# A change to a kernel

A Trainium2 kernel in raw Bass. Each change is traced through the code before it is run; then its result is given, and at the end why.

## The inputs

From the reference program:

~~~python
D_MODEL = 1024
BATCH = 1
SEQ = 512
DEPTH = 1
CTX_LEN = 256
GRID_W = 64
ATTN_HEADS = 8
ATTN_KV_HEADS = 2
ATTN_GROUP = ATTN_HEADS // ATTN_KV_HEADS
HEAD_DIM = 128
ROPE_AXIS_DIM = HEAD_DIM // 2
ROPE_THETA = 10000.0
Q_BLOCK = 128
GDN_HEADS = 8
GDN_DK = 128
GDN_DV = 128
GDN_CHUNK = 64
SHORT_CONV = 3
D_FF = 2816
FFN_CONV = 3
NORM_EPS = 1e-6
ATTN_Q_W = ATTN_HEADS * HEAD_DIM
ATTN_KV_W = ATTN_KV_HEADS * HEAD_DIM
GDN_QK_W = GDN_HEADS * GDN_DK
GDN_V_W = GDN_HEADS * GDN_DV
GDN_CONV_W = 2 * GDN_QK_W + GDN_V_W
IN_SPLITS = (ATTN_KV_W, ATTN_KV_W, GDN_CONV_W, 2 * GDN_HEADS, 2 * GDN_HEADS, ATTN_Q_W, GDN_V_W, 2 * D_MODEL)
CTX_COLS = 2 * ATTN_KV_W + GDN_CONV_W + 4 * GDN_HEADS
IN_COLS = CTX_COLS + ATTN_Q_W + GDN_V_W + 2 * D_MODEL
DEPTH_2 = 2
CHUNK = 64
D_MIX = D_MODEL
POOL_WIDTH = D_MIX // 4
DIFF_WIDTH = D_MIX // 2
GLA_WIDTH = D_MIX // 4
POOL_WINDOWS = (2, 4, 8, 16)
POOL_GROUPS = len(POOL_WINDOWS)
POOL_GDIM = POOL_WIDTH // POOL_GROUPS
EPS = 1e-6
def setup_inputs(seed=0):
    out = dict(first_inputs(seed))
    for name, value in second_inputs(seed + 1).items():
        if name != "x":
            out[name + "_2"] = value
    return out
def setup_inputs(seed=0):
    import zlib
    import numpy as np
    out = dict(_drawn_inputs(seed))
    spreads = {}
    factors = {'q_norm_w': 8.0,
     'k_norm_w': 8.0,
     'gdn_norm_w': 5.855,
     'ffn_conv_b': 4.752,
     'diff_lq2_2': 5.708,
     'gla_b_gate_2': 3.51,
     'gla_norm_g_2': 3.23}
    for name, (base, spread) in spreads.items():
        noise = np.random.default_rng([zlib.crc32(name.encode()), seed]).standard_normal(out[name].shape)
        drawn = base * np.exp(spread * noise) if base else spread * noise
        out[name] = jnp.asarray(drawn.astype(out[name].dtype))
    for name, factor in factors.items():
        out[name] = (out[name] * factor).astype(out[name].dtype)
    return out
~~~

## The kernel

This version passes the check below. Parts that the changes do not touch are left out, as marked.

~~~python
from contextlib import ExitStack
import concourse.bass as bass
import numpy as np
from concourse import mybir
F32 = mybir.dt.float32
F32R = mybir.dt.float32r
ALU = mybir.AluOpType
ACT = mybir.ActivationFunctionType
AX_X = mybir.AxisListType.X
P = 128
D = 1024
KD = D // P
# ... lines 13 to 32 left out
RING = 4
# ... lines 34 to 39 left out
    at = 0
# ... lines 41 to 50 left out
    at = 0
# ... lines 52 to 58 left out
NTAB = _table_columns()
# ... lines 60 to 100 left out
class Signal:
# ... lines 102 to 106 left out
    def dma(self):
        self.total += 16
        return self.sem, 16
    def at(self, n):
        return self.sem, self.base + n
def build(nc, t_vecs, t_mats, t_tabs, t_rope, t_x, t_w, out):
    with ExitStack() as top:
        signals = {}
        def sig(name):
            if name not in signals:
                signals[name] = Signal(top.enter_context(nc.semaphore(name)))
            return signals[name]
# ... lines 119 to 132 left out
        ring = sb(top, "ring", RING, UNIT)
        w_hi, w_lo = sbr(top, "w_hi", 2, UNIT), sbr(top, "w_lo", 2, UNIT)
        vecs = sb(top, "vecs", NVEC)
        tabs = sb(top, "tabs", NTAB)
# ... lines 137 to 140 left out
        def tab(name, i=0, n=P):
            return tabs[:, TAB[name] + i:TAB[name] + i + n]
# ... lines 143 to 156 left out
        loaded = [top.enter_context(nc.semaphore(f"unit_loaded{s}")) for s in range(RING)]
        unit_used, hi_ok, lo_ok = sig("unit_used"), sig("w_hi_made"), sig("w_lo_made")
        at = {"issued": 0, "used": 0, "hi": 0, "lo": 0}
        def stream_weights(sp, n_stage):
            at["stage_end"] = unit_used.base + max(n_stage, 1)
            last = min(at["used"] + n_stage + RING, len(units))
            for n in range(at["issued"], last):
                m = n - RING
                if m >= 0 and whole[m]:
                    sp.wait_ge(unit_used.sem, m + 1)
                elif m >= 0:
                    sp.wait_ge(lo_ok.sem, n_split[m] + 1)
                w = units[n]
                sp.dma_start(ring[:, n % RING, 0:w.shape[1]], w).then_inc(loaded[n % RING], 16)
            at["issued"] = last
        def ready_to_split(which, j):
            at[which] = max(at[which], unit_used.base)
            while at[which] <= min(unit_used.base + j, at["stage_end"]) and at[which] < len(units) and not whole[at[which]]:
                n = at[which]
                at[which] += 1
                yield n, n_split[n] % 2, units[n].shape[1]
        def split_hi(act, j):
            for n, slot, width in ready_to_split("hi", j):
                act.wait_ge(loaded[n % RING], 16 * (n // RING + 1))
                if n >= 2:
                    act.wait_ge(unit_used.sem, n - 1)
                nc.scalar.copy(w_hi[:, slot, 0:width], ring[:, n % RING, 0:width]).then_inc(*hi_ok.one())
        def split_lo(dve, j):
            for n, slot, width in ready_to_split("lo", j):
                dve.wait_ge(hi_ok.sem, n_split[n] + 1)
                if n >= 2:
                    dve.wait_ge(unit_used.sem, n - 1)
                nc.vector.tensor_tensor(w_lo[:, slot, 0:width], ring[:, n % RING, 0:width],
                                        as_f32(w_hi[:, slot, 0:width]), ALU.subtract).then_inc(*lo_ok.one())
        def unit(pe):
            n = at["used"]
            at["used"] += 1
            if whole[n]:
                pe.wait_ge(loaded[n % RING], 16 * (n // RING + 1))
                return ring[:, n % RING, :]
            pe.wait_ge(lo_ok.sem, n_split[n] + 1)
            return w_hi[:, n_split[n] % 2, :], w_lo[:, n_split[n] % 2, :]
        def pair(n):
            return ps[:, 2 * (n % 4):2 * (n % 4) + 2, :].rearrange("p b n -> p (b n)")
        def product(pe, w, src, dst, n_tok, k0=0, nk=KD, start=True, stop=True):
            for k in range(nk):
                for wi, xi in ((0, 0), (0, 1), (1, 0)):
                    for a, b in ((0, min(n_tok, LAT)), (LAT, n_tok)):
                        if a < b:
                            mm = nc.tensor.matmul(dst[:, a:b], w[wi][:, k * P:(k + 1) * P],
                                                  src[xi][:, k0 + k, a:b], start=start and k == wi == xi == 0,
                                                  stop=stop and k == nk - 1 and wi == 1)
            return mm
        def product_tok(pe, w, src, dst_of, n_tiles, cols, k0=0, nk=KD, start=True, stop=True):
            for t in range(n_tiles):
                for k in range(nk):
                    for xi, wi in ((0, 0), (0, 1), (1, 0)):
                        mm = nc.tensor.matmul(dst_of(t), src[xi][:, k0 + k, t * P:(t + 1) * P],
                                              w[wi][:, k * cols:(k + 1) * cols],
                                              start=start and k == wi == xi == 0,
                                              stop=stop and k == nk - 1 and xi == 1)
            return mm
        def mod_rows(pe, half, dst):
            cv = cs[:].rearrange("p (k v) -> p k v", v=2)
            w = unit(pe)
            for k in range(4):
                mm = nc.tensor.matmul(dst, cv[:, 4 * half + k, :], w[:, k * 2 * P:(k + 1) * 2 * P],
                                      start=half == 0 and k == 0, stop=half == 1 and k == 3)
            mm.then_inc(*unit_used.one())
        def mod_columns(g, rows, bank, turned):
            for c in range(2):
                j = 2 * g + c
                mm = nc.tensor.transpose(ps[:, bank, 2 * j:2 * j + 2], rows[:, c * P:(c + 1) * P], ident[0:2, 0:2])
            mm.then_inc(*turned.one())
        def mod_bias(dve, a, b, bank, mod_b):
            nc.vector.tensor_tensor(mod[:, a:b, :], ps[:, bank, 2 * a:2 * b].rearrange("p (j v) -> p j v", v=2),
                                    vec("b_mod", a, b - a).unsqueeze(2).to_broadcast([P, b - a, 2]),
                                    ALU.add).then_inc(*mod_b.one())
            dve.wait_ge(*mod_b.at(1))
            c = KD if a == 0 else 4 * KD
            nc.vector.tensor_scalar(mod[:, c:c + KD, :], mod[:, c:c + KD, :], 1.0, None,
                                    ALU.add).then_inc(*mod_b.one())
        norm_in = [sig(f"norm_in{k}") for k in range(KD)]
        def stage_modulation(x, scratch, sq_scratch):
            sq_ok, sum_ok = sig("norm_sq"), sig("norm_sum")
            sq = sq_scratch[:].rearrange("p h n -> p (h n)")[:, 0:2 * TOK].rearrange("p (b n) -> p b n", b=2)
            landed, silu_c, mod_b = sig("inputs_landed"), sig("silu_c"), sig("mod_b")
            rows_ok, turned = sig("mod_rows"), sig("mod_turned")
            rows = scratch[0:2, :, 0:2 * P]
            with nc.Block() as block:
                @block.sync
                def _(sp):
                    sp.dma_start(vecs[:], t_vecs).then_inc(*landed.dma())
                    for n in range(MOD_FIRST + RING):
# ... lines 251 to 264 stand in the diff
                            act.wait_ge(*sum_ok.at(k - 1))
                        nc.scalar.activation(sq[:, k % 2, :], x[:, k, :], ACT.Square).then_inc(*sq_ok.one())
                    act.wait_ge(*landed.at(32))
                @block.tensor
                def _(pe):
                    pe.wait_ge(*silu_c.at(1))
                    for g in range(MOD_FIRST // 2):
                        if g > 1:
# ... lines 273 to 280 stand in the diff
                                    mm = nc.tensor.matmul(pair(2)[:, a:b], ones, sq[:, k % 2, a:b],
                                                          start=k == 0, stop=k == KD - 1)
                                mm.then_inc(*sum_ok.one())
                    for g in range(MOD_FIRST // 2):
                        pe.wait_ge(*rows_ok.at(g + 1))
                        mod_columns(g, rows[:, g], 0, turned)
                @block.vector
                def _(dve):
                    for g in range(MOD_FIRST // 2):
                        dve.wait_ge(*unit_used.at(2 * g + 2))
                        nc.vector.tensor_copy(rows[:, g], ps[0:2, 1 + g % 2, 0:2 * P]).then_inc(*rows_ok.one())
                    dve.wait_ge(*turned.at(MOD_FIRST // 2))
                    mod_bias(dve, 0, MOD_FIRST, 0, mod_b)
            stage_end()
        def norm_steps(ctx, src, dst, n_tok, scale_of, shift_of=None, summed=False):
            sq_ok, sum_ok, root_ok, rstd_ok = (sig("norm_sq"), sig("norm_sum"), sig("norm_root"),
                                               sig("norm_rstd"))
            scaled, high, low = sig("norm_scaled"), sig("norm_hi"), sig("norm_low")
            parts = [(0, LAT)] + ([(LAT, TOK)] if n_tok > LAT else [])
            np_ = len(parts)
            split = dst is not src
            sq = sb(ctx, "norm_sq_buf", 2, n_tok)
            root = sb(ctx, "norm_root_buf", n_tok)
            acc = pair(2)
            def norm_act(act):
                if not summed:
                    for k in range(KD):
                        if k > 1:
                            act.wait_ge(*sum_ok.at(k - 1))
                        nc.scalar.activation(sq[:, k % 2, :], src[:, k, 0:n_tok], ACT.Square).then_inc(*sq_ok.one())
                    act.wait_ge(*sum_ok.at(KD))
                nc.scalar.activation(root[:], acc[:, 0:n_tok], ACT.Sqrt, scale=1.0 / D,
                                     bias=tab("eps", 0, 1)).then_inc(*root_ok.one())
                split_hi(act, 1)
                if split:
                    for k in range(KD):
                        for p, (a, b) in enumerate(parts):
                            act.wait_ge(*scaled.at(np_ * k + p + 1))
                            x, y = sq[:, k % 2, a:b], dst[0][:, k, a:b]
                            if shift_of is None:
                                mm = nc.scalar.copy(y, x)
                            else:
                                mm = nc.scalar.activation(y, x, ACT.Identity, bias=shift_of(k, p))
                            mm.then_inc(*high.one())
            def norm_pe(pe):
                if not summed:
                    for k in range(KD):
                        pe.wait_ge(*sq_ok.at(k + 1))
                        for a, b in parts:
                            mm = nc.tensor.matmul(acc[:, a:b], ones, sq[:, k % 2, a:b],
                                                  start=k == 0, stop=k == KD - 1)
                        mm.then_inc(*sum_ok.one())
            def norm_dve(dve):
                def low_parts(k):
                    for p, (a, b) in enumerate(parts):
                        dve.wait_ge(*high.at(np_ * k + p + 1))
                        x, hi, lo = sq[:, k % 2, a:b], as_f32(dst[0][:, k, a:b]), dst[1][:, k, a:b]
                        if shift_of is None:
                            mm = nc.vector.tensor_tensor(lo, x, hi, ALU.subtract)
                        else:
                            mm = nc.vector.scalar_tensor_tensor(out=lo, in0=x, scalar=shift_of(k, p),
                                                                in1=hi, op0=ALU.add, op1=ALU.subtract)
                        mm.then_inc(*low.one())
                dve.wait_ge(*root_ok.at(1))
                nc.vector.reciprocal(root[:], root[:]).then_inc(*rstd_ok.one())
                split_lo(dve, 1)
                dve.wait_ge(*rstd_ok.at(1))
                for k in range(KD):
                    if split and k > 1:
                        dve.wait_ge(*low.at(np_ * (k - 1)))
                    for p, (a, b) in enumerate(parts):
                        y = sq[:, k % 2, a:b] if split else dst[:, k, a:b]
                        nc.vector.scalar_tensor_tensor(
                            out=y, in0=src[:, k, a:b], scalar=scale_of(k, p),
                            in1=root[:, a:b], op0=ALU.mult, op1=ALU.mult).then_inc(*scaled.one())
                    if split and k >= 1:
                        low_parts(k - 1)
                if split:
                    low_parts(KD - 1)
            return norm_act, norm_pe, norm_dve
        def product_of_norm(pe, w, src, dst):
# ... lines 362 to 367 left out
        def stage_norm(src, dst, n_tok, *args, store=None, **kwargs):
            scaled, stored = sig("norm_scaled"), sig("norm_stored")
            with ExitStack() as s:
                norm_act, norm_pe, norm_dve = norm_steps(s, src, dst, n_tok, *args, **kwargs)
                with nc.Block() as block:
                    @block.sync
                    def _(sp):
                        stream_weights(sp, 0)
                        if store is not None:
                            for k in range(KD):
                                sp.wait_ge(*scaled.at(k + 1))
                                sp.dma_start(store[k], dst[:, k, :]).then_inc(*stored.dma())
# ... lines 380 to 390 left out
        def stage_attn_inputs(h, norm, q, kk, vtok, spare):
# ... lines 392 to 398 left out
            with ExitStack() as s:
# ... lines 400 to 405 left out
                with nc.Block() as block:
                    @block.sync
                    def _(sp):
                        sp.dma_start(rope[:], t_rope).then_inc(*rope_in.dma())
# ... lines 410 to 504 left out
        def stage_attention(q, kk, vtok, pt, spill):
# ... lines 506 to 510 left out
            mod_b, rows_ok, turned = sig("mod_b"), sig("mod_rows"), sig("mod_turned")
# ... lines 512 to 514 left out
            with ExitStack() as s:
# ... lines 516 to 524 left out
                with nc.Block() as block:
                    @block.sync
                    def _(sp):
                        per = n_rest // HEADS
                        for h in range(HEADS):
                            stream_weights(sp, per * (h + 1))
                            sp.wait_ge(*o_ok.at(h + 1))
                            sp.dma_start(spill[h], o[:, h % 2, :]).then_inc(*spilled[h % 2].dma())
# ... lines 533 to 573 left out
                    def _(dve):
# ... lines 575 to 594 left out
                        mod_bias(dve, MOD_FIRST, 6 * KD, 7, mod_b)
# ... lines 596 to 620 left out
        def stage_gdn_inputs(h, q, kk, v, beta, log_a, spare, spill):
# ... lines 622 to 637 left out
            with ExitStack() as s:
# ... lines 639 to 642 left out
                with nc.Block() as block:
                    @block.sync
                    def _(sp):
                        stream_weights(sp, n_items + 1)
                        for k in range(KD):
                            sp.wait_ge(*whole_ok.at(k + 1))
                            sp.dma_start(spill[k], hw[:, k % 2, :]).then_inc(*spilled[k % 2].dma())
# ... lines 650 to 1080 left out
        def stage_gdn_out(h, o_tok, gdn, attn, y, mats, spill_h, spill_attn):
# ... lines 1082 to 1086 left out
            with ExitStack() as s:
# ... lines 1088 to 1091 left out
                with nc.Block() as block:
                    @block.sync
                    def _(sp):
                        for k in range(KD):
                            sp.dma_start(y[:, k, :], spill_h[k]).then_inc(*norm_in[k].dma())
                        for k in range(KD):
                            sp.wait_ge(*h_lo.at(k + 1))
                            sp.dma_start(y[:, k, :], spill_attn[k]).then_inc(*norm_in[k].dma())
                        stream_weights(sp, GH)
                        sp.dma_start(mats[:], t_mats).then_inc(*mats_in.dma())
# ... lines 1102 to 1127 left out
                    def _(act):
                        split_hi(act, 1)
                        for k in range(KD):
                            act.wait_ge(*norm_in[k].at(16))
# ... lines 1132 to 1135 left out
                        for n in range(GH):
# ... lines 1137 to 1143 left out
                            act.wait_ge(*norm_in[n].at(32))
# ... lines 1145 to 1230 left out
        def stage_project(src, x, nk, gain_of=None, load=None, sums=True):
# ... lines 1232 to 1235 left out
            with ExitStack() as s:
                sq = sb(s, "project_sq", 2, LAT)
                xs = src if given else (sbr(s, "src_hi_buf", nk, LAT), sbr(s, "src_lo_buf", nk, LAT))
                with nc.Block() as block:
                    @block.sync
                    def _(sp):
                        if load is not None:
                            for k in range(KD):
                                sp.dma_start(x[:, k, :], load[k][:, 0:LAT]).then_inc(*norm_in[k].dma())
# ... lines 1245 to 1290 left out
                    def _(dve):
# ... lines 1292 to 1297 left out
                        for n in range(KD):
                            if load is not None:
                                dve.wait_ge(*norm_in[n].at(16))
# ... lines 1301 to 1870 left out
        with ExitStack() as s:
# ... lines 1872 to 1889 left out
            with ExitStack() as s2:
# ... lines 1891 to 1898 left out
                stage_project(y, x, KD, gain_of=lambda n: mod[:, 2 * KD + n, 0:1], load=t_x)
# ... lines 1900 to 1942 left out
def kernel(**inputs):
# ... lines 1944 to 1949 left out
    def put(name, a, at=0):
# ... lines 1951 to 1977 left out
    tabs, rope = shape_tables()
# ... lines 1979 to 2029 left out
    build(nc, dram("vecs", vecs), dram("mats", mats), dram("tabs", tabs), dram("rope", rope),
# ... lines 2031 to 2034 left out
~~~

## The check

Each version is built for the chip and then run in the instruction-level simulator with its race detector on. The run must end, and the outputs must be finite and agree with the reference within bounds. A version can fail by a data race, a semaphore race, a deadlock, NaN or inf, wrong values, a read of memory that it has not written, or a refusal by the build. The simulator fills memory that was never written with NaN and refuses most reads of bytes that still belong to an earlier tile. The race detector takes semaphore waits and drains, with what follows from them, as order. Queue order serves between TensorE's matmuls and transposes, except in the row-tile case below; on another engine it does not order a compute instruction's write after an earlier compute instruction's read, whatever the distance. It also counts as data races, when nothing orders them, two engines on one PSUM bank and 32-partition quadrant, reads included; two matmuls from different row tiles of one tiling mode into one bank and quadrant; and two Pool instructions in which different Q7 cores both read or both write the same 16 partitions, the cores being counted from each operand's start partition. A wait on an engine's compute instruction covers its earlier compute instructions. Most reads of SBUF or PSUM bytes last written under another tensor's name are refused, padding included.

## Change 1, to the kernel above

~~~diff
--- before.py
+++ after.py
@@ -251,14 +251,16 @@
                         if n >= RING:
                             sp.wait_ge(*unit_used.at(n - RING + 1))
                         sp.dma_start(ring[:, n % RING, 0:units[n].shape[1]], units[n]).then_inc(loaded[n % RING], 16)
+                        if n == RING - 1:
+                            sp.dma_start(tabs[:], t_tabs).then_inc(*landed.dma())
+                        if 0 <= n - RING < KD:
+                            k = n - RING
+                            sp.dma_start(x[:, k, :], t_x[k]).then_inc(*norm_in[k].dma())
                     at["issued"] = MOD_FIRST + RING
                 @block.scalar
                 def _(act):
                     act.wait_ge(*landed.at(16))
                     nc.scalar.activation(cs[:], vec("c", 0, 16), ACT.Silu).then_inc(*silu_c.one())
-                    act.dma_start(tabs[:], t_tabs).then_inc(*landed.dma())
-                    for k in range(KD):
-                        act.dma_start(x[:, k, :], t_x[k]).then_inc(*norm_in[k].dma())
                     for k in range(KD):
                         act.wait_ge(*norm_in[k].at(16))
                         if k > 1:
@@ -273,8 +275,8 @@
                             pe.wait_ge(*rows_ok.at(g - 1))
                         for half in range(2):
                             mod_rows(pe, half, ps[0:2, 1 + g % 2, 0:2 * P])
-                        for k in range(2 * g - KD, 2 * g - KD + 2):
-                            if k >= 0:
+                        for k in (2 * g - 4, 2 * g - 3):
+                            if 0 <= k < KD:
                                 pe.wait_ge(*landed.at(32))
                                 pe.wait_ge(*sq_ok.at(k + 1))
                                 for a, b in ((0, LAT), (LAT, TOK)):
~~~

### Trace

1. The hunks in order.
 - Sync queue: after the ring load of n = 3 it now issues the `tabs` load, signalling `landed`. For n = 4 to 11 it also issues the load of `x[:, k]`, k = n - 4, signalling `norm_in[k]`.
 - Scalar queue: it loses both of those DMA issues and keeps `act.wait_ge(*landed.at(16))`, the Silu, and the square loop.
 - Tensor queue: the sum-of-squares matmuls for k move from g with k = 2g-8, 2g-7 to g with k = 2g-4, 2g-3. They write `pair(2)` and increment `sum_ok`.

2. Do all k still occur? The old range ends at k = 7 when g = 7, so `MOD_FIRST // 2` is at least 8. The new pairs are g=2: 0,1; g=3: 2,3; g=4: 4,5; g=5: 6,7. At g=0 and g=1 the values are negative, and from g=6 on they are 8 or more; `0 <= k < KD` drops both. Eight increments of `sum_ok` result, with `start` at k=0 and `stop` at k=7, as before. The sync loop runs to at least n = 19, so n = 4..11 covers all eight x tiles, and each `norm_in[k]` still receives one 16.

3. Can the earlier sums close a wait cycle? Load x[0] comes after `unit_used.at(1)`, x[1] after at(2), and x[k] after at(k+1). At g=2 the PE has issued units 0 to 5 before it waits for `sq_ok.at(1)` and at(2). Units 4 and 5 need ring loads behind at(1) and at(2), which units 0 and 1 supply. Squares 0 and 1 wait on no sum. Square 2 needs `sum_ok.at(1)`, made at g=2; x[2] needs at(3), already made. At g=3, units 6 and 7 load behind at(3) and at(4), and x[3] needs at(4). At g=5, x[7] needs at(8), and twelve units are done by then. The rows wait `rows_ok.at(g - 1)` depends only on VectorE copies, which follow `unit_used`. No cycle appears.

4. Do the moved matmuls touch a busy bank? `pair(2)` is banks 4 and 5. The rows use banks 1 and 2, and the turned columns use bank 0. VectorE reads banks 1 and 2 during this stretch, so no bank is shared with the sums. The square slots `k % 2` are guarded by `sum_ok.at(k - 1)`.

5. Is the constant operand `ones` present? Its definition is left out. The PE waits `landed.at(32)` before the first sum at g=2, and 32 is the full total of two DMAs of 16, so both `vecs` and `tabs` have landed by then. That wait has only one way to be met.

6. What meets `act.wait_ge(*landed.at(16))`? Two DMAs increment `landed`: `sp.dma_start(vecs[:], t_vecs).then_inc(*landed.dma())` and the `tabs` load. In the old code the `tabs` load stood on the Scalar queue after this very wait and after the Silu, so at the time of the wait only `vecs` could have contributed, and 16 meant that `vecs` had landed.

7. Does anything on the new queue hold `tabs` back? The sync queue issues `vecs`, then ring loads for n = 0, 1, 2, 3. The only wait is under `if n >= RING`, first taken at n = 4. The `tabs` load is issued at n = 3, before any wait. So `vecs` and `tabs` are in flight together on one semaphore.

8. Does issuing both from one queue order them? The Trainium skill's DMA page says completion is not FIFO per issuing engine, and that a DMA runs on up to 16 SDMA engines, each adding its increment as it finishes; for two DMAs in flight sharing a semaphore, a wait for the first 16 may pass on the second's early increments. For example, 12 engines done with `vecs` plus 4 that have also finished `tabs` give 16 while part of `vecs` is missing. Then `nc.scalar.activation(cs[:], vec("c", 0, 16), ACT.Silu)` reads `vecs` unordered with its write. The suspicion stands: this wait can be met by different increments.

9. Remaining signals: `norm_in[k]` has one DMA per semaphore here, and later uses wait at base plus 16 or 32 in their own stages. Each `loaded[s]` slot is reissued only after `unit_used.at(n - RING + 1)`, whose unit waited for that slot's load. These stay unambiguous.

10. Weighing: the loop shift, banks and waits close. The one fault is the shared `landed` semaphore at 16, present on every schedule because no wait separates the two issues. Its consequence is a possible early read of `vecs`, a data race behind the same cause. The forecast is that the detector reports the ambiguous wait first, as a semaphore race.

Verdict before the run: it fails with a semaphore race (chance of passing: 6 in 100).

### Result

The version failed with a semaphore race.

~~~text
SemaphoreRace: Activation (I-101) waits for semaphore $117 inputs_landed >= 16, which can be met by SP (I-52) (incremented it to 16) and also by SP (I-57) (incremented it to 32): on hardware the wait may pass after either.
~~~

## Trying a fix

Step 8 found this fault: Activation I-101 is the wait for `inputs_landed` >= 16, I-52 fits the `vecs` load (to 16) and I-57 the `tabs` load (to 32). The `tabs` issue needs a wait for `vecs`; placed on the sync queue, it spares the Silu a wait for `tabs`.

~~~diff
--- before.py
+++ after.py
@@ -253,4 +253,5 @@
                         sp.dma_start(ring[:, n % RING, 0:units[n].shape[1]], units[n]).then_inc(loaded[n % RING], 16)
                         if n == RING - 1:
+                            sp.wait_ge(*landed.at(16))
                             sp.dma_start(tabs[:], t_tabs).then_inc(*landed.dma())
                         if 0 <= n - RING < KD:
~~~

All increments of `tabs` now follow the sixteen of `vecs`, so Activation's wait for 16 has one meaning and 32 still means both. The new wait depends only on the `vecs` load, issued earlier, so no cycle forms; the load of n = 4 already waited for a unit that follows the Silu. Totals and buffers stay unchanged. What remains is a fault in the moved sums that the first report hid, which the trace makes unlikely. Chance of passing: 93 in 100.

The patched version passed the check.

The run confirms that the race is gone and that nothing else in the change fails the check; the patched version was not run on a chip. The patch cures the fault, because `tabs` is issued only once `vecs` has landed. It gives up the overlap of those two loads. The loads after `tabs` on the sync queue already waited for a unit that follows the Silu. The moved issues and sums stay, and no other printed place needs mending.

## Why change 1 failed

The rule comes from the message and from the Trainium skill's DMA page: with two DMAs in flight on one semaphore, early engine completions of the second can fill the count before the first has landed. Before the change, the Scalar queue's own wait for 16 stood in front of the `tabs` issue. After it, no wait separates the two issues, so a chip could run the Silu on stale `vecs`, a harm of timing (not run).

The trace in hindsight. The forecast before the run was right. Steps 6 to 8 decided it, and they hold: two DMAs raise `landed`, no wait stands between their issues, and one wait asks for 16.

Steps 2 and 5 lean on the left-out definitions of `MOD_FIRST` and `ones`. The patched version keeps the moved sums and x loads and passes, which bears out steps 3 and 4 in the simulator.

To carry over. When a DMA is moved to another queue, check which wait stood before it and whether its semaphore is shared: without that wait, a smaller count can be met by either DMA, so a load in flight that is waited for on its own needs its own semaphore, or a wait for it before the second DMA is issued.
